# A change to a kernel

A Trainium2 kernel in raw Bass. Each change is traced through the code before it is run; then its result is given, and at the end why.

## The inputs

From the reference program:

~~~python
D_MODEL = 1024
BATCH = 1
SEQ = 256
DEPTH = 1
D_MIX = D_MODEL
MLA_HEADS = 8
MLA_NOPE = 64
MLA_ROPE = 32
MLA_V = 64
MLA_Q_RANK = 384
MLA_KV_RANK = 256
ROPE_BASE = 10000.0
MOBA_HEADS = 8
MOBA_HEAD_DIM = 64
MOBA_BLOCK = 256
MOBA_TOPK = 3
Q_BLOCK = 128
D_FF = 2816
FFN_RES = 0.5
EPS = 1e-6
NEG_INF = -1e30
IN_SPLITS = (MLA_Q_RANK, MLA_KV_RANK, MLA_ROPE,
             MOBA_HEADS * MOBA_HEAD_DIM, MOBA_HEADS * MOBA_HEAD_DIM, MOBA_HEADS * MOBA_HEAD_DIM)
D_IN = sum(IN_SPLITS)
D_CAT = MLA_HEADS * MLA_V + MOBA_HEADS * MOBA_HEAD_DIM
DEPTH_2 = 2
CHUNK = 64
N_MIXERS = 4
NORM_EPS = 1e-6
PLE_DIM = 256
SSD_D_INNER = 2 * D_MODEL
SSD_HEAD_DIM = 64
SSD_HEADS = SSD_D_INNER // SSD_HEAD_DIM
SSD_GROUPS = 4
SSD_HEADS_PER_GROUP = SSD_HEADS // SSD_GROUPS
SSD_STATE = 128
SSD_CONV = 4
SSD_CONV_DIM = SSD_D_INNER + 2 * SSD_GROUPS * SSD_STATE
SSD_IN_DIM = SSD_D_INNER + SSD_CONV_DIM + SSD_HEADS
RET_HEADS = 4
RET_QK_DIM = D_MODEL // RET_HEADS
DIFF_HEADS = 8
def setup_inputs(seed=0):
    out = dict(first_inputs(seed))
    for name, value in second_inputs(seed + 1).items():
        if name != "x":
            out[name + "_2"] = value
    return out
def setup_inputs(seed=0):
    import zlib
    import numpy as np
    out = dict(_drawn_inputs(seed))
    spreads = {}
    factors = {'ffn1_norm': 4.05,
     'mix_norm': 4.4,
     'mla_q_norm': 8.0,
     'mla_kv_norm': 8.0,
     'ffn2_norm': 5.013,
     'ffn_norm_2': 5.385,
     'ple_norm_2': 5.606,
     'ret_norm_2': 3.23}
    for name, (base, spread) in spreads.items():
        noise = np.random.default_rng([zlib.crc32(name.encode()), seed]).standard_normal(out[name].shape)
        drawn = base * np.exp(spread * noise) if base else spread * noise
        out[name] = __import__('jax').numpy.asarray(drawn.astype(out[name].dtype))
    for name, factor in factors.items():
        out[name] = (out[name] * factor).astype(out[name].dtype)
    return out
~~~

## The kernel

This version passes the check below. Parts that the changes do not touch are left out, as marked.

~~~python
from contextlib import ExitStack
import numpy as np
import concourse.bass as bass
from concourse import mybir
ALU = mybir.AluOpType
ACT = mybir.ActivationFunctionType
AX_X = mybir.AxisListType.X
F32 = mybir.dt.float32
F32R = mybir.dt.float32r
I32 = mybir.dt.int32
U32 = mybir.dt.uint32
P = 128
S = 256
NT = S // P
# ... lines 15 to 19 left out
BANK = 512
# ... lines 21 to 27 left out
NOPE, VD, HD, HEADS = 64, 64, 64, 8
QK = NOPE + ROPE
LATENT = Q_RANK + KV_RANK + ROPE
MOBA = HEADS * HD
SOFT_RING = 3
TRI = 3 * P
DI = 2048
SSD_HEADS, SSD_GROUPS, SSD_P = 32, 4, 64
HEADS_OF_GROUP = SSD_HEADS // SSD_GROUPS
SSD_RING = 4
TURN_BANKS = ((0, 1, 6, 7, 2, 3, 4, 5), (4, 5, 6, 7, 0, 1, 2, 3))
CONV_DIM = DI + 2 * SSD_GROUPS * P
# ... lines 40 to 46 stand in the diff
        Z_STEP_OF_HEAD[head] = step
        step += 1
        if step % KD == 0:
            Z_DONE_AT[head] = step // KD - 1
assert step == SSD_GROUPS * KD
SPLIT_AT_HEAD = {max(head - 4, 1): z_step // 4 for head, z_step in Z_STEP_OF_HEAD.items() if z_step % 4 == 0 and z_step >= 8}
# ... lines 53 to 64 left out
C_ID, C_TRI, C_STRI = 0, 128, 256
C_MASK = 384
C_MASKT = C_MASK + TRI
C_INV = C_MASKT + TRI
# ... lines 69 to 72 left out
R_COS = R_DECAY + RET_HEADS * TRI
# ... lines 74 to 77 left out
T_OF = {n: i for i, n in enumerate((N_FFN1, N_MIX, N_FFN2, N_SSD, N_PEER0, N_PLE0, N_RET, N_PEER1, N_PLE1))}
ROW_OF = {n: i for i, n in enumerate((N_FINAL1, N_PEER0, N_PEER1, N_FINAL))}
(E_FFN1, E_MIX, E_FFN2, E_SSD, E_RET) = range(5)
BUSY_BEFORE = {N_FFN1: 0, N_MIX: 3, N_FFN2: 3, N_SSD: 10, N_PEER0: 0, N_PEER1: 0}
WHOLE_NO = {n: i for i, n in enumerate(BUSY_BEFORE)}
TURN_BANK = 4
TILE_NO = {(n, t): NT * i + t for i, n in enumerate((N_PLE0, N_RET, N_PLE1)) for t in range(NT)}
# ... lines 85 to 108 left out
SPLIT_NO = {u: i for i, u in enumerate(SPLIT_UNITS)}
# ... lines 110 to 137 left out
def build(nc, x, pos_row, pos_col, consts_d, ret_consts_d, vecs_d, gains_d, gain_cols_d, wide_d, units_d, conv_d, pt_d, uv0, uv1, out):
    with ExitStack() as ctx:
        def sb(name, shape, dt=F32):
            return ctx.enter_context(nc.sbuf_tensor(name, shape, dt))
        def sem(name):
            return ctx.enter_context(nc.semaphore(name))
# ... lines 144 to 147 left out
        bank = [ctx.enter_context(nc.psum_tensor(f"bank{i}", [P, BANK], F32)) for i in range(8)]
# ... lines 149 to 169 left out
        ident = consts[:, C_ID:C_ID + P]
        tri = consts[:, C_TRI:C_TRI + P]
# ... lines 172 to 179 left out
        ARENA = 23808
        arena, arena_rounded = twins("arena", [P, ARENA])
        def region(offsets, name, *dims, place=arena):
            size = int(np.prod(dims))
            at = offsets[0]
            offsets[0] += size
            assert offsets[0] <= ARENA, (name, offsets[0])
            flat = place[:, at:at + size]
            if len(dims) == 1:
                return flat
            letters = "abcd"[:len(dims)]
            return flat.rearrange(f"p ({' '.join(letters)}) -> p {' '.join(letters)}",
                                  **{k: v for k, v in zip(letters[1:], dims[1:])})
        def parts(offsets, name, *dims):
            return [region(offsets, f"{name}_{part}", *dims, place=arena_rounded) for part in ("hi", "lo")]
        at = [0]
        sg = region(at, "sg", 2, 2, S)
        h_full = region(at, "h_full", 2, S)
        hT = parts(at, "hT", 2, 2, S)
# ... lines 199 to 203 left out
        cT = parts(at, "cT", 5, S)
# ... lines 205 to 213 left out
        dist = region(at, "dist", TRI)
        far = region(at, "far", TRI)
# ... lines 216 to 218 left out
        at = [at_k]
# ... lines 220 to 223 left out
        at = [at_soft]
        nbias = region([at_q], "nbias", SOFT_RING, TRI)
        sbias = region(at, "sbias", SOFT_RING, TRI)
        prob = region(at, "prob", SOFT_RING, TRI)
        probT = region(at, "probT", SOFT_RING, TRI)
# ... lines 229 to 237 left out
        at = [0]
        bc = region(at, "bc", 8, S)
        z = region(at, "z", NT, DI)
        at_xs = at[0]
        xs = region(at, "xs", NT, DI)
        xdt = region(at, "xdt", NT, DI)
        y = region(at, "y", NT, DI)
        at_conv = at[0]
# ... lines 246 to 261 stand in the diff
        rv = region(at, "rv", NT, DI)
        rgate = region(at, "rgate", NT, DI)
        ro = region(at, "ro", NT, DI)
        rot = region(at, "rot", 2, 2, 2, S)
        rsd = region(at, "rsd", 2, TRI)
        ret_consts = region(at, "ret_consts", R_END)
        decay = ret_consts[:, R_DECAY:R_DECAY + RET_HEADS * TRI].rearrange("p (h c) -> p h c", c=TRI)
        ret_cos = ret_consts[:, R_COS:R_COS + S]
        ret_sin = ret_consts[:, R_SIN:R_SIN + S]
        roT = parts([0], "roT", 16, S)
        at = [0]
        rows_uv = region(at, "rows_uv", SLOTS, 2 * D)
        pT = parts([at[0]], "pT", 2, S)
# ... lines 275 to 281 left out
        at = [0]
# ... lines 283 to 374 left out
        cum_ready = sem("cum_ready")
# ... lines 376 to 379 left out
        xs_ready = sem("xs_ready")
        z_ready = sem("z_ready")
        z_gated = sem("z_gated")
        skip_ready = sem("skip_ready")
# ... lines 384 to 389 stand in the diff
        w_used = sem("w_used")
        y_gated = sem("y_gated")
        grp_squared = sem("grp_squared")
        grp_mean = sem("grp_mean")
# ... lines 394 to 417 left out
        gather_turn = sem("gather_turn")
        dot_done = sem("dot_done")
        gelu_done = sem("gelu_done")
        diag_ready = sem("diag_ready")
# ... lines 422 to 427 stand in the diff
                eng.wait_ge(x_loaded[t], 16)
            elif n == N_SSD:
                eng.wait_ge(normed, 2 * N_FINAL1 + t + 1)
            else:
# ... lines 432 to 435 left out
        def _(sp):
# ... lines 437 to 452 left out
            for layer, first in enumerate((A_PLE0 + 1, A_PLE1 + 1)):
# ... lines 454 to 467 left out
        def _(pool):
            def gathers(layer):
                table = (uv0, uv1)[layer]
                done = layer * ROWS * TOPK
                def two_rows(pair, i):
                    for par in range(2):
                        if pair == 0 and par == 0:
                            pool.wait_ge(expert_early, layer + 1)
                        else:
                            pool.wait_ge(expert_ready, i * 2 + (layer * (ROWS + 1) + 2 * pair + par + 1))
                        for k in range(TOPK):
                            if (pair, par, k) == (0, 0, EARLY_ROWS):
                                pool.wait_ge(expert_ready, layer * (ROWS + 1) + 1)
                            slot = k % SLOTS
                            pool.wait_ge(slot_free, i * (2 * TOPK) + (done + SLOTS * layer + (2 * pair + par) * TOPK + k + 1))
# ... lines 483 to 494 left out
            for t in range(NT):
                nc.gpsimd.tensor_tensor(
                    y[:, t, :].rearrange("p (h c) -> p h c", c=SSD_P), xs[:, t, :].rearrange("p (h c) -> p h c", c=SSD_P),
                    vecs[:, V_SKIP:V_SKIP + SSD_HEADS].unsqueeze(2).to_broadcast([P, SSD_HEADS, SSD_P]),
                    ALU.mult).then_inc(skip_ready, 1)
# ... lines 500 to 516 left out
        def _(act):
            n_act = [0]
            def link(ins):
                n_act[0] += 1
                ins.then_inc(act_order, 1)
                act.wait_ge(act_order, n_act[0])
            def copy(o, i):
                return nc.scalar.activation(o, i, ACT.Copy)
            units_split = [0]
            def high_part(u, i=0):
# ... lines 527 to 530 left out
                copy(w_hi[:, no % HIGHS, :], lw[:, u % RING, :]).then_inc(hi_ready, 1)
# ... lines 532 to 543 left out
            def norm(n, ahead=0):
# ... lines 545 to 548 left out
                for t in range(NT):
# ... lines 550 to 552 left out
                    nc.scalar.activation(rt[:, t:t + 1], ss[:, t:t + 1], ACT.Sqrt, bias=eps, scale=1.0 / D).then_inc(root_ready, 1)
# ... lines 554 to 556 left out
                if n in T_OF:
                    for b in range(4):
                        act.wait_ge(turned, 4 * WHOLE_NO[n] + b + 1)
                        for e in range(2):
                            k = 2 * b + e
                            ins = nc.scalar.activation(xT[0][:, k, :], bank[TURN_BANK + b][:, e * S:(e + 1) * S], ACT.Identity,
                                                       scale=gain_col[:, T_OF[n], k:k + 1])
# ... lines 564 to 566 left out
            def root_tile(n, t):
# ... lines 568 to 570 left out
                nc.scalar.activation(rt[:, t:t + 1], ss[:, t:t + 1], ACT.Sqrt, bias=eps, scale=1.0 / D).then_inc(root_ready, 1)
# ... lines 572 to 599 left out
            def angles():
                act.wait_ge(ang_ready, 1)
                nc.scalar.activation(sin[:, :, :], ang[:, :, :], ACT.Sin)
                nc.scalar.activation(cos[:, :, :], ang[:, :, :], ACT.Sin, scale=0.5).then_inc(sin_ready, 1)
            def attention():
                multiplied(A_MIX + 3)
                copy(u1[:, 0, 0:LATENT // 2], bank[0][:, 0:LATENT // 2])
                copy(u1[:, 0, LATENT // 2:], bank[1][:, 0:LATENT // 2]).then_inc(latent_act, 1)
                for i in range(0, 4, 2):
                    multiplied(A_MIX + 3 + i + 1)
                    copy(mqkT[:, 2 * i:2 * i + 2, :], bank[4 + i][:, :].rearrange("p (k s) -> p k s", s=S)).then_inc(mqk_act, 1)
# ... lines 611 to 622 left out
                for t in range(NT):
                    copy(mv[:, t, :], bank[t][:, :]).then_inc(mv_act, 1)
                for i, n in enumerate((2, 2, 1)):
                    act.wait_ge(cT_done, i + 1)
                    copy(cT[0][:, 2 * i:2 * i + n, :], bank[2 + i][:, 0:n * S].rearrange("p (k s) -> p k s", s=S)).then_inc(cT_act, 1)
                multiplied(A_MIX + 11)
                for t in range(NT):
                    for c in range(2):
                        copy(q[:, t, 4 * c:4 * c + 4, :], bank[(5, 6, 7, 2)[2 * t + c]][:, 0:4 * QK].rearrange("p (h c) -> p h c", c=QK)).then_inc(q_act, 1)
                multiplied(A_MIX + 12)
                for t in range(NT):
                    for c in range(2):
                        src = bank[(0, 1, 3, 4)[2 * t + c]][:, :].rearrange("p (h c) -> p h c", c=NOPE + VD)
                        copy(kf[:, t, 4 * c:4 * c + 4, 0:NOPE], src[:, :, 0:NOPE]).then_inc(kv_act, 1)
                        copy(vv[:, t, 4 * c:4 * c + 4, :], src[:, :, NOPE:]).then_inc(kv_act, 1)
                for i in range(0, 8, 2):
                    act.wait_ge(qkT_done, i + 1)
                    dst = (qT, kT)[i // 4]
                    copy(dst[0:QK, 2 * (i % 4):2 * (i % 4) + 2, :], bank[i][0:QK, :].rearrange("p (h s) -> p h s", s=S)).then_inc(qkT_act, 1)
                def exps_of(g):
# ... lines 643 to 646 left out
                    nc.scalar.activation(prob[:, slot, 0:P], sbias[:, slot, 0:P], ACT.Exp, bias=nmax[:, slot, 0:1],
                                         accum_out=psum_of[:, 0, g:g + 1])
                    nc.scalar.activation(prob[:, slot, P:], sbias[:, slot, P:], ACT.Exp, bias=nmax[:, slot, 1:2],
                                         accum_out=psum_of[:, 1, g:g + 1]).then_inc(p_ready, 1)
                def probT_copy(g):
# ... lines 652 to 654 left out
                    copy(probT[:, g % SOFT_RING, :], bank[2 + g % 2][:, 0:TRI]).then_inc(pT_ready, 1)
# ... lines 656 to 661 left out
                for b in range(4):
                    act.wait_ge(catT_done, b + 1)
                    copy(xT[0][:, 2 * b:2 * b + 2, :], bank[b][:, :].rearrange("p (k s) -> p k s", s=S)).then_inc(catT_act, 1)
# ... lines 665 to 668 left out
            def group_turn(m):
                dst = (yT, roT)[m]
                for i in range(8):
                    act.wait_ge(yT_done, 8 * m + i + 1)
                    copy(dst[0][:, 2 * i:2 * i + 2, :], bank[TURN_BANKS[m][i]][:, :].rearrange("p (k s) -> p k s", s=S)).then_inc(yT_act, 1)
# ... lines 674 to 676 left out
            def ssd():
                act.wait_ge(vecs_loaded, 16)
                nc.scalar.activation(ssd_a[:, :], vecs[:, V_ALOG:V_ALOG + SSD_HEADS], ACT.Exp)
                multiplied(A_SSD + 2)
                copy(dt_turned[0:SSD_HEADS, :], bank[6][0:SSD_HEADS, 0:S]).then_inc(dt_moved, 1)
                act.wait_ge(dt_abs, 1)
                nc.scalar.activation(dts[:, 2], dts[:, 1], ACT.Exp, scale=-1.0).then_inc(dt_exp, 1)
                act.wait_ge(dt_one, 1)
                nc.scalar.activation(dts[:, 4], dts[:, 3], ACT.Ln).then_inc(dt_log, 1)
                def first_tap(i):
# ... lines 687 to 691 left out
                    for e in range(2):
                        c = 2 * i + e
                        nc.scalar.activation(conv_acc[:, i % 2, e, :], bank[i % 4][:, e * S:(e + 1) * S], ACT.Identity,
                                             bias=conv[:, c, 4:5], scale=conv[:, c, 3:4]).then_inc(conv_first, 1)
# ... lines 696 to 704 left out
                def xs_copy(i):
                    act.wait_ge(xs_done, i + 1)
                    copy(xs[:, :, 2 * P * i:2 * P * (i + 1)], bank[4 + i % 2][:, :].rearrange("p (t n) -> p t n", t=NT)).then_inc(xs_ready, 1)
                for i in range(CONV_PAIRS + 2):
                    if i < CONV_PAIRS:
                        first_tap(i)
                    if 1 <= i <= CONV_PAIRS:
# ... lines 712 to 728 stand in the diff
                    for t in range(NT):
                        copy(z[:, t, c * BANK:(c + 1) * BANK], bank[6 + t][:, :]).then_inc(z_ready, 1)
                def silu(c):
                    act.wait_ge(z_ready, NT * (c + 1))
                    for t in range(NT):
                        part = z[:, t, c * BANK:(c + 1) * BANK]
                        nc.scalar.activation(part, part, ACT.Silu).then_inc(z_gated, 1)
                def squares(g, tiles=range(NT)):
                    for t in tiles:
# ... lines 738 to 740 left out
                        nc.scalar.activation(xn[:, 0, 0:GROUP], y[:, t, g * GROUP:(g + 1) * GROUP], ACT.Square,
                                             accum_out=gss[:, t, g:g + 1]).then_inc(grp_squared, 1)
                for i in range(SSD_HEADS):
                    decay_of(i)
                    g, e = i // HEADS_OF_GROUP - 1, i % HEADS_OF_GROUP
# ... lines 746 to 754 left out
                silu(SSD_GROUPS - 1)
                squares(SSD_GROUPS - 2)
                square_root_table(N_FINAL + 1)
                for g in range(SSD_GROUPS - 1):
                    group_root(0, g)
                squares(SSD_GROUPS - 1)
                group_root(0, SSD_GROUPS - 1)
                group_turn(0)
            def retention():
                for c in range(4):
                    multiplied(A_RET + 2 * (c + 1))
                    copy(rv[:, 0, c * BANK:(c + 1) * BANK], bank[4 + 2 * (c % 2)][:, :]).then_inc(rv_act, 1)
# ... lines 767 to 789 left out
            def peer_keys(layer):
# ... lines 791 to 793 left out
                copy(wide[:, :], lw[:, first % RING, :]).then_inc(lw_used, 1)
                act.dma_start(pt_whole, pt_d[:, layer]).then_inc(pt_loaded, 16)
            def peer(layer):
                first = (A_PEER0, A_PEER1)[layer]
                def queries(i):
# ... lines 799 to 801 left out
                    copy(pqT[:, i % 2], bank[4 + i % 2][:, :].rearrange("p (k s) -> p k s", s=S)).then_inc(pq_act, 1)
                def scores(i):
                    act.wait_ge(score_done, 8 * layer + i + 1)
                    src = bank[6 + i % 2][:, :].rearrange("p (t k) -> p t k", t=NT)
                    for t in ((slice(0, NT),) if i < 7 else (slice(0, 1), slice(1, 2))):
                        dst = score[:, 0:ROWS, :].rearrange("p (t r) k -> p t r k", t=NT)[:, t, i, :]
                        copy(dst, src[:, t, :]).then_inc(score_act, 1)
# ... lines 809 to 818 left out
                def beside(slot):
# ... lines 820 to 826 left out
                    if slot == PROJ_AT - 8:
                        split((A_PLE0, A_PLE1)[layer] + 1)
                        act.wait_ge(pt_loaded, 16 * (layer + 1))
                        copy(pT[0], pt_whole).then_inc(pT_high, 1)
# ... lines 831 to 911 left out
        def _(dve):
            n_dve = [0]
            V = nc.vector
            def link(ins):
                n_dve[0] += 1
                ins.then_inc(dve_order, 1)
                dve.wait_ge(dve_order, n_dve[0])
            units_split = [0]
            def low_part(u, i=0):
                no = SPLIT_NO[u]
                dve.wait_ge(hi_ready, i * 12 + (no + 1))
                V.tensor_tensor(w_lo[:, u % RING, :], lw[:, u % RING, :], w_hi[:, no % HIGHS, :].bitcast(F32),
                                ALU.subtract).then_inc(lo_ready, 1)
# ... lines 925 to 981 left out
            def add_to_h(sources, scale=None, last=True):
                for i, (b, t, c) in enumerate(sources):
                    part = h[:, t, c:c + BANK]
# ... lines 985 to 996 left out
            def ffn(f):
                first = (A_FFN1, A_FFN2)[f]
                def hidden(j, i=0):
# ... lines 1000 to 1009 left out
                    V.tensor_tensor(hT[1][:, j % 2], h_full[:, :, :], hT[0][:, j % 2].bitcast(F32), ALU.subtract).then_inc(hT_ready, 1)
# ... lines 1011 to 1024 left out
            def positions():
# ... lines 1026 to 1032 left out
                spans = ((0, 0, P), (1, P, S))
# ... lines 1034 to 1042 left out
                parts = (6.25, 0.03125, 31.0 / 16384.0)
# ... lines 1044 to 1063 left out
            def attention():
# ... lines 1065 to 1081 left out
                for i, n in enumerate((2, 2, 1)):
                    dve.wait_ge(cT_act, i + 1)
                    low_of(cT, slice(2 * i, 2 * i + n), bank[2 + i][:, 0:n * S]).then_inc(cT_dve, 1)
                kr = Q_RANK + KV_RANK
                link(rope(u1[:, :, kr:kr + HALF], u1[:, :, kr + HALF:], [P, NT, HALF]))
                for t in range(NT):
                    V.tensor_copy(kf[:, t, :, NOPE:], u1[:, t, kr:].unsqueeze(1).to_broadcast([P, HEADS, ROPE])).then_inc(k_built, 1)
# ... lines 1089 to 1096 left out
                def normalise(m):
                    heads = slice(m * HEADS, (m + 1) * HEADS)
# ... lines 1099 to 1106 left out
                for g in range(2 * HEADS):
                    bias = mask
# ... lines 1109 to 1111 left out
                    if g >= HEADS:
                        bias = nbias[:, g % SOFT_RING, :]
# ... lines 1114 to 1117 left out
                    scale = float(np.float32(QK ** -0.5)) if g < HEADS else HD ** -0.5
                    slot = g % SOFT_RING
                    V.scalar_tensor_tensor(sbias[:, slot, :], bank[g % 2][:, 0:TRI], scale, bias, ALU.mult, ALU.add).then_inc(s_read, 1)
# ... lines 1121 to 1126 left out
                for b in range(4):
                    dve.wait_ge(catT_act, b + 1)
                    low_of(xT, slice(2 * b, 2 * b + 2), bank[b][:, :]).then_inc(catT_dve, 1)
# ... lines 1130 to 1133 left out
            def group_mean(m, g):
                dve.wait_ge(grp_squared, 8 * m + 2 * (g + 1))
                V.tensor_scalar(gms[:, :, g:g + 1], gss[:, :, g:g + 1], 1.0 / GROUP, EPS, ALU.mult, ALU.add).then_inc(grp_mean, 1)
            def group_norm(m, g, src, gate):
# ... lines 1138 to 1141 left out
                for t in range(NT):
                    part = src[:, t, g * GROUP:(g + 1) * GROUP]
                    ins = V.scalar_tensor_tensor(part, part, grs[:, t, g:g + 1], wide[:, g * GROUP:(g + 1) * GROUP], ALU.mult, ALU.mult)
                    if gate is not None:
                        link(ins)
                        ins = V.tensor_tensor(part, part, gate[:, t, g * GROUP:(g + 1) * GROUP], ALU.mult)
                    ins.then_inc(grp_ready, 1)
            def group_out(m, src, gate=None):
                dst = (yT, roT)[m]
                def low(g):
                    for i in (2 * g, 2 * g + 1):
                        dve.wait_ge(yT_act, 8 * m + i + 1)
                        low_of(dst, slice(2 * i, 2 * i + 2), bank[TURN_BANKS[m][i]][:, :]).then_inc(yT_dve, 1)
                for g in range(4):
# ... lines 1156 to 1158 left out
                    if g == 0 and m == 0:
                        group_mean(0, SSD_GROUPS - 1)
                    if g >= 1:
                        low(g - 1)
                    if g == 2:
                        split((A_PEER0, A_PEER1)[m] - 8 + HIGHS)
                low(3)
# ... lines 1166 to 1168 left out
            def ssd():
                raw, mag, e, one, log, rest, inv, dt, ncum, a = (dts[:, i] for i in range(10))
# ... lines 1171 to 1173 left out
                for t in range(NT):
                    link(V.tensor_tensor(raw[:, t, :], bank[7][:, t * SSD_HEADS:(t + 1) * SSD_HEADS], vecs[:, V_DTB:V_DTB + SSD_HEADS], ALU.add))
# ... lines 1176 to 1179 left out
                link(V.scalar_tensor_tensor(rest, one, -1.0, e, ALU.add, ALU.subtract))
                link(V.reciprocal(inv, one))
                link(V.tensor_tensor(rest, rest, inv, ALU.mult))
                dve.wait_ge(dt_log, 1)
                link(V.tensor_tensor(rest, log, rest, ALU.subtract))
                link(V.scalar_tensor_tensor(dt, raw, 0.0, rest, ALU.max, ALU.add))
                V.scalar_tensor_tensor(a, dt, -1.0, ssd_a[:, :].unsqueeze(1).to_broadcast([P, NT, SSD_HEADS]), ALU.mult, ALU.mult).then_inc(a_ready, 1)
                def cums():
# ... lines 1188 to 1201 stand in the diff
                    split(A_SSD + 1 + i + 1 + AHEAD)
                    dve.wait_ge(conv_first, 2 * (i + 1))
                    for tap in range(1, 4):
                        for e2 in range(2):
                            c = 2 * i + e2
                            acc = conv_acc[:, i % 2, e2, tap:]
                            ins = V.scalar_tensor_tensor(acc, bank[i % 4][:, e2 * S:(e2 + 1) * S - tap], conv[:, c, 3 - tap:4 - tap], acc,
                                                         ALU.mult, ALU.add)
                        if tap < 3:
                            link(ins)
                    ins.then_inc(conv_done, 1)
# ... lines 1213 to 1222 stand in the diff
                    if g == 0:
                        dve.wait_ge(skip_ready, NT)
                    for t in tiles:
                        part = y[:, t, g * GROUP:(g + 1) * GROUP]
                        link(V.tensor_tensor(part, bank[2 + 2 * (g % 2) + t][:, :], part, ALU.add))
                        V.tensor_tensor(part, part, z[:, t, g * GROUP:(g + 1) * GROUP], ALU.mult).then_inc(y_gated, 1)
# ... lines 1229 to 1238 stand in the diff
                    if g >= 0 and e in (6, 7):
                        gate_y(g, (e - 6,))
                    if g >= 1 and e == 5:
                        group_mean(0, g - 1)
                group_mean(0, SSD_GROUPS - 2)
                gate_y(SSD_GROUPS - 1)
                group_out(0, y)
            def retention():
# ... lines 1247 to 1250 left out
                for i in range(8):
# ... lines 1252 to 1254 left out
                    V.tensor_tensor(by_cos, src, ret_cos.unsqueeze(1).to_broadcast([P, 2, S]), ALU.mult)
                    link(V.tensor_tensor(by_sin, src, ret_sin.unsqueeze(1).to_broadcast([P, 2, S]), ALU.mult))
                    dst = (rqT, rkT)[i // 4]
                    V.tensor_tensor(dst[:, 2 * (i % 4), :], by_cos[:, 0, :], by_sin[:, 1, :], ALU.subtract)
                    V.tensor_tensor(dst[:, 2 * (i % 4) + 1, :], by_sin[:, 0, :], by_cos[:, 1, :], ALU.add).then_inc(rotated, 1)
                for i in range(RET_HEADS):
# ... lines 1261 to 1263 left out
                    V.tensor_tensor(rsd[:, i % 2, :], bank[4 + i % 2][:, 0:TRI], decay[:, i, :], ALU.mult).then_inc(rsd_ready, 1)
# ... lines 1265 to 1277 left out
            def peer(layer):
# ... lines 1279 to 1285 left out
                def sums(of, n):
                    half = n // EARLY_ROWS
                    shape = [P, half, n, EARLY_ROWS]
                    return V.tensor_tensor(of[:, 0:n * n].rearrange("p (c a b) -> p c a b", c=half, a=n),
                                           top_v[:, 0, 0:n].unsqueeze(1).unsqueeze(3).to_broadcast(shape),
                                           top_v[:, 1, 0:n].rearrange("p (c b) -> p c b", c=half).unsqueeze(2).to_broadcast(shape), ALU.add)
# ... lines 1292 to 1294 left out
                def first_pick():
                    flat = [cand[:, i].rearrange("p a b -> p (a b)") for i in range(2)]
                    whole, early, late = slice(0, TOPK), slice(0, EARLY_ROWS), slice(EARLY_ROWS, TOPK)
                    def experts(at, n):
# ... lines 1299 to 1301 left out
                        for c, marks in enumerate((iota, iota_pos)):
                            ins = V.tensor_tensor(hot[:, c, at, 0:n], sel_f[:, c, at].unsqueeze(2).to_broadcast(shape),
                                                  marks[:, 0:n].unsqueeze(1).to_broadcast(shape), ALU.is_equal)
                        link(ins)
                        for c in range(2):
                            ins = V.tensor_tensor(hot[:, c, at, 0:n], hot[:, c, at, 0:n],
                                                  top_f[:, c, 0:n].unsqueeze(1).to_broadcast(shape), ALU.mult)
# ... lines 1309 to 1409 left out
                def beside(slot):
# ... lines 1411 to 1415 left out
                    if slot == PROJ_AT - 5:
                        dve.wait_ge(pT_high, layer + 1)
                        V.tensor_tensor(pT[1], pt_whole, pT[0].bitcast(F32), ALU.subtract).then_inc(pT_low, 1)
# ... lines 1419 to 1457 left out
            def ple(layer):
                n, first = (N_PLE0, N_PLE1)[layer], (A_PLE0, A_PLE1)[layer] + 1
                def gated(c, t):
                    part = slice(c * BANK, (c + 1) * BANK)
# ... lines 1462 to 1503 left out
        def _(pe):
            unit = [0]
            def mm(o, lhsT, rhs, start, stop, **more):
                return nc.tensor.matmul(o, lhsT, rhs, start=start, stop=stop, **more)
# ... lines 1508 to 1524 left out
            def both(parts, *at):
# ... lines 1526 to 1641 left out
            def attention():
# ... lines 1643 to 1682 left out
                def scores(g):
# ... lines 1684 to 1687 left out
                    mm(bank[g % 2][:, P:TRI], qh[:, P:S], kh[:, :], True, True).then_inc(s_done, 1)
                def turn(g):
# ... lines 1690 to 1692 left out
                    for b in range(3):
                        ins = nc.tensor.transpose(bank[2 + g % 2][:, b * P:(b + 1) * P], prob[:, g % SOFT_RING, b * P:(b + 1) * P], ident)
                    ins.then_inc(pT_done, 1)
                def values(g):
# ... lines 1697 to 1700 left out
                    mm(o[0], probT[:, g % SOFT_RING, 0:P], v[0], True, True)
                    mm(o[1], probT[:, g % SOFT_RING, P:2 * P], v[0], True, False)
                    mm(o[1], probT[:, g % SOFT_RING, 2 * P:], v[1], False, True).then_inc(pv_done, 1)
# ... lines 1704 to 1710 left out
                for b in range(4):
                    if b % 2 == 0:
                        pe.wait_ge(attn_ready, b + 2)
                    for k in range(2):
                        for t in range(NT):
                            ins = nc.tensor.transpose(bank[b][:, k * S + t * P:k * S + (t + 1) * P], attn[:, t, (2 * b + k) * P:(2 * b + k + 1) * P], ident)
# ... lines 1717 to 1720 left out
            def group_out(m, src, srcT):
                def turn(g):
# ... lines 1723 to 1726 left out
                    for i in (2 * g, 2 * g + 1):
                        for k in range(2):
                            for t in range(NT):
                                ins = nc.tensor.transpose(bank[TURN_BANKS[m][i]][:, k * S + t * P:k * S + (t + 1) * P], src[:, t, (2 * i + k) * P:(2 * i + k + 1) * P], ident)
                        ins.then_inc(yT_done, 1)
                if m == 0:
                    pe.wait_ge(e_ready, SSD_HEADS)
# ... lines 1734 to 1738 left out
                for c in range(2):
                    steps = row_steps([(bank[TURN_BANKS[m][2 * c + t]][:, :], t, 0, BANK) for t in range(NT)], srcT, (4, 4, 4, 4), BANK, c == 1)
                    if c == 0:
                        for g in (2, 3):
                            for _ in range(4):
                                next(steps)
                            turn(g)
                    for _ in steps:
                        pass
            def ssd():
                def steps():
                    w = [a[:, 0:KD * SSD_HEADS].rearrange("p (k n) -> p k n", k=KD) for a in next_unit()]
                    for k in range(KD):
                        ins = product(bank[6][0:SSD_HEADS, 0:S], both(w, ALL, k, ALL), both(xT, ALL, k, ALL), k == 0, k == KD - 1)
                    ins.then_inc(lw_used, 1)
                    pe.wait_ge(dt_moved, 1)
                    for t in range(NT):
                        ins = nc.tensor.transpose(bank[7][:, t * SSD_HEADS:(t + 1) * SSD_HEADS], dt_turned[0:SSD_HEADS, t * P:(t + 1) * P],
                                                  ident[0:SSD_HEADS, 0:SSD_HEADS])
                    ins.then_inc(dt_back, 1)
                def cums():
                    pe.wait_ge(a_ready, 1)
                    a = dts[:, 9]
                    for t in range(NT):
# ... lines 1763 to 1769 stand in the diff
                    if i >= 2:
                        pe.wait_ge(xs_ready, i - 1)
                    for t in range(NT):
                        for e in range(2):
                            ins = nc.tensor.transpose(bank[4 + i % 2][:, (2 * t + e) * P:(2 * t + e + 1) * P],
                                                      conv_out[:, i % 2, e, t * P:(t + 1) * P], ident)
# ... lines 1776 to 1785 left out
                        xs_turn(i - 2)
                def gates():
                    for c in range(SSD_GROUPS):
                        if c >= 1:
                            pe.wait_ge(z_ready, NT * c)
# ... lines 1791 to 1834 stand in the diff
                turn_tile(N_RET, 0)
                for c in range(4):
                    if c >= 2:
                        pe.wait_ge(rv_act, c - 1)
                        pe.wait_ge(rv_dve, c - 1)
# ... lines 1840 to 1851 left out
                def scores(i):
                    if i >= 2:
                        pe.wait_ge(rsd_ready, i - 1)
                    for a, n in ((0, S), (P, P)):
                        o = bank[4 + i % 2][:, 2 * a:2 * a + n]
                        for e in range(2):
                            ins = mm(o, rkT[:, 2 * i + e, a:a + P], rqT[:, 2 * i + e, a:], e == 0, e == 1)
                    ins.then_inc(rs_done, 1)
                def outputs(i):
                    pe.wait_ge(rsd_ready, i + 1)
                    if i >= 1:
                        pe.wait_ge(ro_ready, NT * i)
                    o = [bank[6 + t][:, :] for t in range(NT)]
                    v = [rv[:, t, i * RET_V:(i + 1) * RET_V] for t in range(NT)]
                    mm(o[0], rsd[:, i % 2, 0:P], v[0], True, True)
                    mm(o[1], rsd[:, i % 2, P:S], v[0], True, False)
                    mm(o[1], rsd[:, i % 2, S:], v[1], False, True).then_inc(ro_done, 1)
                for i in range(RET_HEADS):
# ... lines 1870 to 1873 left out
                    for _ in range(4):
                        next(steps)
                    outputs(i)
                    for _ in steps:
                        pass
                group_out(1, ro, roT)
            def peer_start(n):
                wait_h(pe, n, NT - 1)
                for b in range(4):
                    ins = mm(bank[b][:, :], zeros, consts[:, 0:BANK], True, True)
                    ins.then_inc(slot_free, SLOTS // 4)
            def peer(layer):
                def scores(i):
# ... lines 1887 to 1889 left out
                    for t in range(NT):
                        for c in range(2):
                            ins = mm(bank[6 + i % 2][:, (2 * t + c) * KEYS:(2 * t + c + 1) * KEYS], pqT[:, i % 2, c, t * P:(t + 1) * P],
# ... lines 1893 to 1960 left out
def blocks(w, first, last, step, kts):
    k_tiles = np.asarray(w).reshape(-1, P, w.shape[-1])
    for a in range(first, last, step):
        k = 0
        for n in kts:
            part = k_tiles[k:k + n, :, a:a + step].transpose(1, 0, 2).reshape(P, -1)
# ... lines 1967 to 2037 left out
~~~

## The check

Each version is built for the chip and then run in the instruction-level simulator with its race detector on. The run must end, and the outputs must be finite and agree with the reference within bounds. A version can fail by a data race, a semaphore race, a deadlock, NaN or inf, wrong values, a read of memory that it has not written, or a refusal by the build. The simulator fills memory that was never written with NaN and refuses most reads of bytes that still belong to an earlier tile.

## Change 1, to the kernel above

~~~diff
--- before.py
+++ after.py
@@ -40,7 +40,8 @@
 CONV_PAIRS = CONV_DIM // (2 * P)
 X_PAIRS = DI // (2 * P)
 GROUP = DI // SSD_GROUPS
-Z_EARLY = 4
+Z_EARLY = 5
+SSD_LAG = 3
 Z_STEP_OF_HEAD, Z_DONE_AT, step = {}, {}, Z_EARLY
 for head in range(SSD_HEADS):
     if step < SSD_GROUPS * KD and head - 1 not in Z_DONE_AT:
@@ -246,16 +247,20 @@
         conv_acc = region(at, "conv_acc", 2, 2, S)
         conv_out = region(at, "conv_out", 2, 2, S)
         cb = region(at, "cb", SSD_GROUPS, TRI)
-        cumT = parts(at, "cumT", TRI)
+        cumT = region(at, "cumT", S, place=arena_rounded)
+        picks = region(at, "picks", SSD_HEADS, place=arena_rounded)
         one_hot = region(at, "one_hot", P, place=arena_rounded)
         later = region(at, "later", P, place=arena_rounded)
         dts = region(at, "dts", 10, NT, SSD_HEADS)
         suffix = region(at, "suffix", SSD_HEADS)
+        to_end = region(at, "to_end", SSD_HEADS)
+        from_start = region(at, "from_start", SSD_HEADS)
         ssd_a = region(at, "ssd_a", SSD_HEADS)
         dt_turned = region([0], "dt_turned", S)
         ee = region([0], "ee", SSD_RING, TRI)
         ww = region([at_conv], "ww", SSD_RING, TRI)
         yT = parts([at_xs], "yT", 16, S)
+        xend, carried = xs[:, 0, :], xs[:, 1, :]
         at = [0]
         rqk = region(at, "rqk", 16, S)
         rqT, rkT = rqk[:, 0:8, :], rqk[:, 8:16, :]
@@ -384,6 +389,10 @@
         xdt_ready = sem("xdt_ready")
         cb_done = sem("cb_done")
         cb_ready = sem("cb_ready")
+        decays_ready = sem("decays_ready")
+        xend_ready = sem("xend_ready")
+        carry_done = sem("carry_done")
+        carry_added = sem("carry_added")
         seg_done = sem("seg_done")
         e_ready = sem("e_ready")
         w_ready = sem("w_ready")
@@ -422,6 +431,8 @@
         pg_ready = sem("pg_ready")
         pT_high = sem("pT_high")
         pT_low = sem("pT_low")
+        def seg_of(i):
+            return bank[i // 2 % 2][:, i % 2 * S:(i % 2 + 1) * S]
         block = ctx.enter_context(nc.Block())
         def wait_h(eng, n, t):
             if n == N_FFN1:
@@ -712,17 +723,18 @@
                         conv_silu(i - 1)
                     if 2 <= i < X_PAIRS + 2:
                         xs_copy(i - 2)
+                act.wait_ge(cum_ready, 1)
+                nc.scalar.activation(to_end, suffix, ACT.Exp)
+                nc.scalar.activation(from_start, dts[:, 8, 1], ACT.Exp, scale=-1.0).then_inc(decays_ready, 1)
                 for g in range(SSD_GROUPS):
                     act.wait_ge(cb_done, g + 1)
                     copy(cb[:, g, :], bank[2 + g][:, 0:TRI]).then_inc(cb_ready, 1)
                 def decay_of(i):
                     act.wait_ge(seg_done, i + 1)
-                    if i == 0:
-                        act.wait_ge(cum_ready, 1)
                     if i >= SSD_RING:
                         act.wait_ge(w_ready, i - SSD_RING + 1)
-                    for b, bias in enumerate((dts[:, 8, 0, i:i + 1], suffix[:, i:i + 1], dts[:, 8, 1, i:i + 1])):
-                        ins = nc.scalar.activation(ee[:, i % SSD_RING, b * P:(b + 1) * P], bank[i % 2][:, b * P:(b + 1) * P], ACT.Exp, bias=bias)
+                    for b, bias in enumerate((dts[:, 8, 0, i:i + 1], dts[:, 8, 1, i:i + 1])):
+                        ins = nc.scalar.activation(ee[:, i % SSD_RING, b * P:(b + 1) * P], seg_of(i)[:, b * P:(b + 1) * P], ACT.Exp, bias=bias)
                     ins.then_inc(e_ready, 1)
                 def gate(c):
                     act.wait_ge(lw_used, A_SSD + 1 + CONV_PAIRS + 2 * (c + 1))
@@ -1188,14 +1200,10 @@
                     dve.wait_ge(cum_done, 1)
                     V.tensor_scalar(ncum, bank[7][:, 0:NT * SSD_HEADS].rearrange("p (t h) -> p t h", t=NT), -1.0, None, ALU.mult)
                     V.tensor_copy(suffix[:, :], bank[7][:, 64:96])
-                    hi, lo = (a[0:SSD_HEADS] for a in cumT)
-                    spans = ((slice(0, S), bank[7][0:SSD_HEADS, P:P + S]), (slice(S, TRI), bank[7][0:SSD_HEADS, 2 * P:P + S]))
-                    for to, sums in spans:
-                        ins = V.tensor_copy(hi[:, to], sums)
-                    link(ins)
-                    for to, sums in spans:
-                        ins = V.tensor_tensor(lo[:, to], sums, hi[:, to].bitcast(F32), ALU.subtract)
-                    ins.then_inc(cum_ready, 1)
+                    both, low = slice(0, 2 * SSD_HEADS), slice(SSD_HEADS, 2 * SSD_HEADS)
+                    link(V.tensor_copy(cumT[both], bank[7][both, P:P + S]))
+                    V.tensor_tensor(cumT[low], bank[7][low, P:P + S], cumT[low].bitcast(F32), ALU.subtract).then_inc(cum_ready, 1)
+                V.tensor_tensor(picks, ident[:, 0:SSD_HEADS], ident[:, SSD_HEADS:2 * SSD_HEADS], ALU.add)
                 V.tensor_copy(one_hot, ident)
                 V.tensor_copy(later, maskT[:, 0:P])
                 for i in range(CONV_PAIRS):
@@ -1213,10 +1221,25 @@
                     if i == 4:
                         cums()
                 dve.wait_ge(xs_ready, X_PAIRS)
+                def by_head(a):
+                    return a.rearrange("p (h c) -> p h c", c=SSD_P)
                 for t in range(NT):
-                    V.tensor_tensor(xdt[:, t, :].rearrange("p (h c) -> p h c", c=SSD_P), xs[:, t, :].rearrange("p (h c) -> p h c", c=SSD_P),
-                                    dt[:, t, :].unsqueeze(2).to_broadcast([P, SSD_HEADS, SSD_P]), ALU.mult).then_inc(xdt_ready, 1)
+                    V.tensor_tensor(by_head(xdt[:, t, :]), by_head(xs[:, t, :]), dt[:, t, :].unsqueeze(2).to_broadcast([P, SSD_HEADS, SSD_P]),
+                                    ALU.mult).then_inc(xdt_ready, 1)
                 split(A_SSD + 1 + CONV_PAIRS + AHEAD)
+                dve.wait_ge(decays_ready, 1)
+                dve.wait_ge(xdt_ready, 1)
+                dve.wait_ge(skip_ready, 1)
+                V.tensor_tensor(by_head(xend), by_head(xdt[:, 0, :]), to_end.unsqueeze(2).to_broadcast([P, SSD_HEADS, SSD_P]),
+                                ALU.mult).then_inc(xend_ready, 1)
+                def carry(g):
+                    part = slice(g * GROUP, (g + 1) * GROUP)
+                    heads = slice(g * HEADS_OF_GROUP, (g + 1) * HEADS_OF_GROUP)
+                    dve.wait_ge(carry_done, g + 1)
+                    dve.wait_ge(skip_ready, NT)
+                    link(V.tensor_tensor(by_head(carried[:, part]), by_head(bank[2 + g][:, :]),
+                                         from_start[:, heads].unsqueeze(2).to_broadcast([P, HEADS_OF_GROUP, SSD_P]), ALU.mult))
+                    V.tensor_tensor(y[:, 1, part], y[:, 1, part], carried[:, part], ALU.add).then_inc(carry_added, 1)
                 def gate_y(g, tiles=range(NT)):
                     dve.wait_ge(w_used, HEADS_OF_GROUP * (g + 1))
                     dve.wait_ge(z_gated, NT * (g + 1))
@@ -1229,10 +1252,14 @@
                 for i in range(SSD_HEADS):
                     if i == 0:
                         dve.wait_ge(cb_ready, SSD_GROUPS)
+                    if i < SSD_GROUPS:
+                        carry(i)
                     dve.wait_ge(e_ready, i + 1)
                     if i >= SSD_RING:
                         dve.wait_ge(w_used, i - SSD_RING + 1)
-                    V.tensor_tensor(ww[:, i % SSD_RING, :], ee[:, i % SSD_RING, :], cb[:, i // HEADS_OF_GROUP, :], ALU.mult).then_inc(w_ready, 1)
+                    V.tensor_tensor(ww[:, i % SSD_RING, 0:S].rearrange("p (b c) -> p b c", c=P),
+                                    ee[:, i % SSD_RING, 0:S].rearrange("p (b c) -> p b c", c=P),
+                                    cb[:, i // HEADS_OF_GROUP, :].rearrange("p (b c) -> p b c", c=P)[:, 0:3:2, :], ALU.mult).then_inc(w_ready, 1)
                     if i in SPLIT_AT_HEAD:
                         split(A_SSD + 1 + CONV_PAIRS + SPLIT_AT_HEAD[i] + 1)
                     g, e = i // HEADS_OF_GROUP - 1, i % HEADS_OF_GROUP
@@ -1763,7 +1790,8 @@
                         mm(bank[7][:, t * SSD_HEADS:(t + 1) * SSD_HEADS], tri, a[:, t, :], True, True)
                     mm(bank[7][:, 64:96], stri, a[:, 0, :], True, True)
                     for t in range(NT):
-                        ins = mm(bank[7][0:SSD_HEADS, (t + 1) * P:(t + 2) * P], a[:, t, :], tri, True, True)
+                        ins = mm(bank[7][0:2 * SSD_HEADS, (t + 1) * P:(t + 2) * P], a[:, t, :].unsqueeze(1).to_broadcast([P, 2, SSD_HEADS]),
+                                 tri, True, True)
                     ins.then_inc(cum_done, 1)
                 def xs_turn(i):
                     pe.wait_ge(conv_act, i + 1)
@@ -1791,44 +1819,45 @@
                         yield from row_steps([(bank[6 + t][:, :], t, 0, BANK) for t in range(NT)], xT, (4, 4), BANK)
                 gate_steps = gates()
                 pe.wait_ge(cum_ready, 1)
-                for _ in range(Z_EARLY):
+                for _ in range(Z_EARLY - 1):
                     next(gate_steps)
                 pe.wait_ge(conv_act, CONV_PAIRS)
                 pe.wait_ge(xs_ready, X_PAIRS)
-                pe.wait_ge(cum_ready, 1)
                 for g in range(SSD_GROUPS):
                     B, C = bc[:, g, :], bc[:, SSD_GROUPS + g, :]
                     mm(bank[2 + g][:, 0:S], B[:, 0:P], C, True, True)
                     mm(bank[2 + g][:, S:TRI], B[:, P:S], C[:, P:S], True, True).then_inc(cb_done, 1)
+                next(gate_steps)
                 pe.wait_ge(cb_ready, SSD_GROUPS)
+                pe.wait_ge(xend_ready, 1)
+                for g in range(SSD_GROUPS):
+                    mm(bank[2 + g][:, :], cb[:, g, P:2 * P], xend[:, g * GROUP:(g + 1) * GROUP], True, True).then_inc(carry_done, 1)
                 pe.wait_ge(xdt_ready, NT)
                 def segments(i):
-                    if i >= 2:
-                        pe.wait_ge(e_ready, i - 1)
-                    o = bank[i % 2]
-                    head = one_hot[0:SSD_HEADS, i:i + 1].to_broadcast([SSD_HEADS, P])
-                    for part in range(2):
-                        mm(o[:, 0:TRI], head, cumT[part][0:SSD_HEADS, :], part == 0, False)
-                    mm(o[:, :].rearrange("p (a c) -> p a c", c=S)[:, :, 0:P], one_hot, later.unsqueeze(1).to_broadcast([P, 2, P]),
+                    if i >= 4:
+                        pe.wait_ge(e_ready, i - 3)
+                    o = seg_of(i)
+                    mm(o, picks[0:2 * SSD_HEADS, i:i + 1].to_broadcast([2 * SSD_HEADS, P]), cumT[0:2 * SSD_HEADS, :], True, False)
+                    mm(o.rearrange("p (a c) -> p a c", c=P), one_hot, later.unsqueeze(1).to_broadcast([P, 2, P]),
                        False, True).then_inc(seg_done, 1)
                 def outputs(i):
                     g, e = i // HEADS_OF_GROUP, i % HEADS_OF_GROUP
                     pe.wait_ge(w_ready, i + 1)
+                    if e == 0 and g < 2:
+                        pe.wait_ge(carry_added, 2 * (g + 1))
                     if e == 0 and g >= 2:
                         pe.wait_ge(y_gated, 2 * (g - 1))
                     o = [bank[2 + 2 * (g % 2) + t][:, e * SSD_P:(e + 1) * SSD_P] for t in range(NT)]
                     v = [xdt[:, t, i * SSD_P:(i + 1) * SSD_P] for t in range(NT)]
                     mm(o[0], ww[:, i % SSD_RING, 0:P], v[0], True, True)
-                    mm(o[1], ww[:, i % SSD_RING, P:S], v[0], True, False)
-                    ins = mm(o[1], ww[:, i % SSD_RING, S:], v[1], False, True)
-                    ins.then_inc(w_used, 1)
-                for i in range(SSD_HEADS + 2):
+                    mm(o[1], ww[:, i % SSD_RING, P:S], v[1], True, True).then_inc(w_used, 1)
+                for i in range(SSD_HEADS + SSD_LAG):
                     if i < SSD_HEADS:
                         segments(i)
                     if i in Z_STEP_OF_HEAD:
                         next(gate_steps)
-                    if i >= 2:
-                        outputs(i - 2)
+                    if i >= SSD_LAG:
+                        outputs(i - SSD_LAG)
                 assert next(gate_steps, None) is None
                 group_out(0, y, yT)
             def retention():
~~~

### Trace

1. Hunks in order.
 - Constants: `Z_EARLY` 4→5, `SSD_LAG = 3`; this moves `Z_STEP_OF_HEAD`, `Z_DONE_AT`, `SPLIT_AT_HEAD`.
 - Regions: `cumT` becomes one [P,256] rounded region; `picks`, `to_end`, `from_start` are new; `xend`, `carried` alias `xs[:, 0]`, `xs[:, 1]`.
 - Four semaphores: `decays_ready`, `xend_ready`, `carry_done`, `carry_added`.
 - `seg_of(i)`: half banks of banks 0 and 1.
 - Scalar: two new Exps; `decay_of` goes from three blocks to two.
 - Vector: `cumT` high and low stacked on 64 partitions, `picks`, `xend`, `carry`, a 256-wide `ww`.
 - Tensor: doubled cum matmul, gate step moved, carry matmuls, new segment guard, lag 3.

2. Schedule constants. From step 5, heads 0, 1, 2 take steps 5, 6, 7 and chunk 0 ends at head 2. Head 3 is skipped and head 4 takes step 8. Chunk 1 ends at head 11, chunk 2 at head 20, chunk 3 at head 29, so the assertion `step == SSD_GROUPS * KD` holds. Step 8's split is keyed to `max(4 - 4, 1)` = head 1, before its use at head 4. Is weight unit 1 ready for the moved fifth step? The Vector split keys start at `z_step >= 8`, and unit 1 is split before Vector's head loop, which `split(A_SSD + 1 + CONV_PAIRS + AHEAD)` ahead of it ensures. The Scalar split lines are left out.

3. Regions. `cumT` shrinks from 768 to 256 words, while the additions are 32+32+32, so space falls. `yT` covers `xs` and `xdt`, but its first write follows `yT_done`, which follows normalisation of `y`, hence every carry and output. That overlay closes.

4. Cum matmul. `a[:, t, :].unsqueeze(1).to_broadcast([P, 2, SSD_HEADS])` is 64 stationary columns and writes partitions 0–63, columns 128–383 of bank 7. Partitions come from dim 0 only, as required. Vector copies `cumT[both]`, links, then subtracts on partitions 32–63; PSUM input, SBUF input and output all start at 32. Rows 0–31 hold the rounded high part and rows 32–63 the remainder. `picks` has ones at rows i and 32+i, so one matmul adds the two. `picks` is written before the conv loop on Vector, and `cum_ready` comes from `cums()` at i = 4, so the Tensor wait on `cum_ready` covers it.

5. Algebra. Old blocks were t0×t0, t0→t1, t1×t1; the middle exponent was cum1 + suffix. The new code factors it: `to_end` = exp(suffix), and `from_start` = exp(−ncum of tile 1) = exp(cum1). The matmul's stationary `cb[:, g, P:2 * P]` is keys of t0 by queries of t1, and its moving `xend` is `xdt[:, 0]` times `to_end`. `[:, 0:3:2, :]` picks blocks 0 and 2 of `cb` for `ww`. Values agree.

6. Reuse of `xs`. `xend` overwrites `xs[:, 0]`: the xdt read is covered by `dve.wait_ge(xdt_ready, 1)`, the GpSimd read by `dve.wait_ge(skip_ready, 1)`. `carried` overwrites `xs[:, 1]` after `skip_ready` NT; the earlier xdt read for t = 1 is covered by `carry_done`, whose matmuls wait for `xend_ready`, raised by a later Vector instruction. `decays_ready` is on the second Exp, behind the first on Scalar's FIFO. The in-place chain in `carry` has a link. The later read of `y` in `gate_y` follows `w_used`, which follows `w_ready` issued after the carries. No race here.

7. Carry banks. `carry_done` g+1 gates Vector's read of bank 2+g; the write waits `cb_ready` 4, so Scalar is out of those banks. Outputs of g = 0 use banks 2, 3 and wait `carry_added` 2; g = 1 uses 4, 5 and waits 4. Groups 2 and 3 wait `y_gated`. This guard is per bank and closes.

8. Can the lag deadlock? At Tensor iteration 3, outputs(0) needs `w_ready` 1 and `carry_added` 2. Vector reaches carry(1) after head 0, which needs `e_ready` 1. At iteration 4, segments needs `e_ready` 1. Middle: ww(16) waits `w_used` 13, made by outputs(12) at iteration 15; outputs(16), at iteration 19, waits `y_gated` 2 from Vector heads 14 and 15. Last: outputs(31) runs at iteration 34, and `group_out` waits `e_ready` 32, reachable from segments(31). No cycle in the printed lines.

9. Segment slots. `return bank[i // 2 % 2][:, i % 2 * S:(i % 2 + 1) * S]`: head 0 is bank 0 columns 0–255, head 1 bank 0 columns 256–511, heads 2 and 3 bank 1, head 4 bank 0 again. By bytes, `pe.wait_ge(e_ready, i - 3)` is exact: segments(4) waits for decay 0, the last reader of its columns. Does segments(1)'s start flag spoil group 0? It clears bits, not data, over the bank, and group 0 has already issued its final matmul. Accumulation closes.

10. Is the same guard enough by bank? segments(0) increments `seg_done`; decay_of(0) then waits `act.wait_ge(seg_done, i + 1)` = 1 and reads bank 0 on all 128 partitions. Tensor goes to segments(1) with no `e_ready` wait, since i < 4, and writes bank 0, other half, on all partitions. Between them stand only `next(gate_steps)` for step 5 and no outputs. No wait places that write before or after Scalar's read of head 0: `seg_done` 1 permits the read before segments(1) completes.

11. It persists. For i = 4, bank 0's previous occupants are heads 0 and 1; the wait `e_ready >= 1` covers head 0 only, so decay_of(1) may still read columns 256–511 while segments(4) writes columns 0–255. For i = 30 the wait is `e_ready >= 27`, covering heads 0–26, while bank 1's other half belongs to head 27. Then segments(31) writes beside decay 30. The removed code used `bank[i % 2]` with `e_ready >= i - 1`, which finished the whole bank's previous reader.

12. Is disjoint columns a defence? The Trainium skill's PSUM page says a TensorE write and a ScalarE read on one bank × quadrant at once raise `PSUM_COLLISION`, disjoint columns included, and that the guard must be by bank × quadrant rather than address. Here all four quadrants are shared. The check names a bank conflict among data races. Whether its detector tests this at bank or byte grain is the remaining doubt.

13. Weighing. Arithmetic, aliases, carry guards, operand starts and the lagged rings close. The one fault is bank 0 and then bank 1 shared by Tensor writes and Scalar reads without order, first met between segments(1) and decay_of(0) and repeated for every pair of heads. It precedes any output. The forecast is a race reported as a PSUM bank conflict; if only overlapping bytes were compared, the version would pass.

Verdict before the run: it fails with a data race (chance of passing: 36 in 100).

### Result

The version was refused by the build.

~~~text
AssertionError: matmul: the stationary operand (lhsT) lowers to [[23808, 128], [0, 2], [1, 32]], which must be a [K, M] pattern with exactly one free dimension (got 3 dims including the partition dim); slice or rearrange lhsT so its free dims merge (the compiler back end: "RHS AP can only have one free dimension")
  line 1980, in _: ssd()
  line 1812, in ssd: cums()
  line 1793, in cums: ins = mm(bank[7][0:2 * SSD_HEADS, (t + 1) * P:(t + 2) * P], a[:, t, :].unsqueeze(1).to_broadcast([P, 2, SSD_HEADS]),
  line 1534, in mm: return nc.tensor.matmul(o, lhsT, rhs, start=start, stop=stop, **more)
~~~

## Trying a fix

The build refuses the stationary operand of the doubled matmul in `cums`. The message's [0, 2] is the zero-step repeat made by `.unsqueeze(1).to_broadcast([P, 2, SSD_HEADS])`, and [1, 32] is one row of heads. A step of 0 and a step of 1 cannot merge, so two free dimensions stay where one is allowed. The change introduced this operand, and step 4 of the trace accepted it. `picks[..., i:i + 1].to_broadcast` has one free dimension, and the carry's `cb` slice is contiguous, so neither repeats the slip. The repair must supply 64 adjacent stationary columns, both copies of a tile's 32 values. Vector can write them to a small region after `a`, with a link between, and raise `a_ready` on the copy. That keeps the single matmul onto partitions 0 to 63.

~~~diff
--- before.py
+++ after.py
@@ -257,4 +257,5 @@
         from_start = region(at, "from_start", SSD_HEADS)
         ssd_a = region(at, "ssd_a", SSD_HEADS)
+        a_twice = region(at, "a_twice", NT, 2, SSD_HEADS)
         dt_turned = region([0], "dt_turned", S)
         ee = region([0], "ee", SSD_RING, TRI)
@@ -1196,5 +1197,6 @@
                 link(V.tensor_tensor(rest, log, rest, ALU.subtract))
                 link(V.scalar_tensor_tensor(dt, raw, 0.0, rest, ALU.max, ALU.add))
-                V.scalar_tensor_tensor(a, dt, -1.0, ssd_a[:, :].unsqueeze(1).to_broadcast([P, NT, SSD_HEADS]), ALU.mult, ALU.mult).then_inc(a_ready, 1)
+                link(V.scalar_tensor_tensor(a, dt, -1.0, ssd_a[:, :].unsqueeze(1).to_broadcast([P, NT, SSD_HEADS]), ALU.mult, ALU.mult))
+                V.tensor_copy(a_twice, a.unsqueeze(2).to_broadcast([P, NT, 2, SSD_HEADS])).then_inc(a_ready, 1)
                 def cums():
                     dve.wait_ge(cum_done, 1)
@@ -1791,5 +1793,5 @@
                     mm(bank[7][:, 64:96], stri, a[:, 0, :], True, True)
                     for t in range(NT):
-                        ins = mm(bank[7][0:2 * SSD_HEADS, (t + 1) * P:(t + 2) * P], a[:, t, :].unsqueeze(1).to_broadcast([P, 2, SSD_HEADS]),
+                        ins = mm(bank[7][0:2 * SSD_HEADS, (t + 1) * P:(t + 2) * P], a_twice[:, t].rearrange("p b c -> p (b c)"),
                                  tri, True, True)
                     ins.then_inc(cum_done, 1)
~~~

The operand becomes one run of 64 words, and `a_ready` now follows both `a` and its copy. The new region takes 128 words, fewer than the 416 that the change freed, so the arena bound holds. The open risk is the fault of steps 10 and 11, which the refusal hid: Tensor writes one half of a segment bank while Scalar may read the other. Whether the race detector compares banks or bytes decides much of the outcome. Chance of passing: 57 in 100.

The patched version failed with a data race.

~~~text
PsumBankConflict: PSUM bank conflict (core 0): Activation READ(bank0) and the earlier PE WRITE(bank0) both use PSUM bank 0, partitions 0-31, and nothing orders them: the earlier instruction is PE instruction #4089 and engine Activation is only synchronized with PE instructions through #4081. Two engines may not access one 2048-byte PSUM bank within the same 32-partition quadrant at the same time, reads included and whether or not their bytes overlap (here partitions 0-127 on PE and 0-127 on Activation): the bank is one single-ported RAM per partition and the hardware does not arbitrate. On trn2 the NEFF runs to completion and NRT reports TRAINIUM_NC_ERROR_TYPE_PSUM_COLLISION (NRT_EXEC_COMPLETED_WITH_ERR, code 1004), a colliding read can return corrupted data and a colliding Activation or DVE write is mostly dropped; measured for every pairing of a PE write, an Activation read or write and a DVE read or write in one block, clean across quadrants and across banks. Order the two with a semaphore wait, or put them on different banks. (neuron-cc's scheduler fences such pairs, in a pass co
~~~

### A second try, on top of the first

The first fault is gone: the kernel now builds and runs, and a second fault that the refusal hid shows. The message sets an Activation READ(bank0) against an earlier PE WRITE(bank0), PE instruction #4089, with Activation synchronized with PE only through #4081. It is cut after that. This fits steps 10 and 11 of the trace. `seg_of` puts heads 0 and 1 on bank 0, `segments(1)` has no wait, and `decay_of(0)` waits only for `seg_done` 1, so nothing orders its read against the write of head 1. Later heads repeat this: `e_ready >= i - 3` leaves the neighbouring half's reader open. A repair must give consecutive heads different banks and make head i wait for decay i - 2, which is `e_ready >= i - 1`. Changing `seg_of` and that guard together does it, since writer and reader share `seg_of`.

~~~diff
--- before.py
+++ after.py
@@ -434,5 +434,5 @@
         pT_low = sem("pT_low")
         def seg_of(i):
-            return bank[i // 2 % 2][:, i % 2 * S:(i % 2 + 1) * S]
+            return bank[i % 2][:, 0:S]
         block = ctx.enter_context(nc.Block())
         def wait_h(eng, n, t):
@@ -1837,6 +1837,6 @@
                 pe.wait_ge(xdt_ready, NT)
                 def segments(i):
-                    if i >= 4:
-                        pe.wait_ge(e_ready, i - 3)
+                    if i >= 2:
+                        pe.wait_ge(e_ready, i - 1)
                     o = seg_of(i)
                     mm(o, picks[0:2 * SSD_HEADS, i:i + 1].to_broadcast([2 * SSD_HEADS, P]), cumT[0:2 * SSD_HEADS, :], True, False)
~~~

Heads i and i + 1 now use different banks, and head i + 2 returns only after decay i has read its bank. Decay i - 2 needs segments(i - 2) and `w_ready` i - 5, both reachable before segments(i), so the tighter guard closes no cycle with the lag of 3. Banks 2 to 5 look ordered by `cb_ready`, `carry_done`, `carry_added` and `y_gated`. What remains is a further hidden fault, in the left-out gate lines or in the values. Chance of passing: 80 in 100.

The patched version passed the check.

The passing run bears out the two patches together; the patched version was not run on a chip. They cure both faults and keep the stacked sums and the carries. Given up are the half banks, which let segments run four heads ahead instead of two. The second cause's "A repair must give consecutive heads different banks" is false: its message also allows "Order the two with a semaphore wait". The first try's "The repair must supply 64 adjacent stationary columns" is also too strict: the message asks only for one free dimension, which two matmuls of plain `a[:, t, :]`, onto partitions 0 to 31 and 32 to 63, would have too. No other printed place needs the same mending.

## Why change 1 failed

The rule that decides the first fault comes from the build's message: a stationary operand must be a [K, M] pattern with one free dimension. Two free dimensions with nonzero steps merge when the outer step equals the inner count times the inner step, here 32 × 1 = 32. Before the change the operand was plain `a[:, t, :]`, which has one.

The Trainium skill's PSUM page gives the second rule: a TensorE write and a ScalarE read of one bank × quadrant need an order, even on disjoint columns. The kernel before the change had it from `bank[i % 2]` with `e_ready` at `i - 1`: consecutive heads stood on different banks, and a bank's previous reader was done before the next write.

On a chip. The build refuses this version, so no program exists and nothing reaches a chip.

The trace in hindsight. Step 4 is a false step: it called the operand "64 stationary columns", checked that partitions come from dim 0, and closed. Writing out the pattern's steps would have shown the repeat. In the printed lines of the passing kernel, 3-D inputs such as `later.unsqueeze(1).to_broadcast([P, 2, P])` stand on the moving side, which was evidence for doubting the new form.

Steps 10 and 11 hold: once the operand was mended, the run stopped on that bank conflict. It also settles step 12's doubt, since between two engines in PSUM the detector compares bank × quadrant and not bytes. Step 12's sentence that the check names a bank conflict among data races is false of the printed check, which lists a data race but does not mention banks. Step 13's "The one fault" is wrong, since it leaves out the operand. Its forecast of a race, and of a pass if only overlapping bytes were compared, was wrong for this version, because the build refused it first.

To carry over. When a change broadcasts or reshapes a matmul's stationary operand, write out its [step, count] pairs and check that the free dimensions merge into one; a step-0 repeat in front of a multi-element dimension does not, though the moving operand may have it. A refusal by the build can hide a race, so guard shared PSUM by bank × quadrant as well.
